# A change to a kernel

A Trainium2 kernel in raw Bass. Each change is traced through the code before it is run; then its result is given, and at the end why.

## The inputs

From the reference program:

~~~python
D_MODEL = 1024
BATCH = 1
SEQ = 512
DEPTH = 2
HEAD_DIM = 64
SB_HEADS = D_MODEL // HEAD_DIM
SW_Q_HEADS = D_MODEL // HEAD_DIM
SW_KV_HEADS = max(1, SW_Q_HEADS // 8)
SW_GROUP = SW_Q_HEADS // SW_KV_HEADS
SW_IN = (SW_Q_HEADS + 2 * SW_KV_HEADS) * HEAD_DIM
WINDOW = 128
BLOCK = 128
ROPE_THETA = 500000.0
ROT_DIM = HEAD_DIM // 4
D_FF = ((8 * D_MODEL // 3 + 255) // 256) * 256
N_MIXERS = 2
N_SB_LAYERS = (DEPTH + 1) // 2
N_SW_LAYERS = DEPTH // 2
EPS = 1e-6
GRID_W = 64
CTX_LEN = 256
A_HEADS = D_MODEL // (2 * HEAD_DIM)
A_WIDTH = A_HEADS * 2 * HEAD_DIM
A_IN_WIDTH = 4 * A_WIDTH
B_HEADS = D_MODEL // HEAD_DIM
B_KV_HEADS = 4
B_GROUP = B_HEADS // B_KV_HEADS
B_WIDTH = B_HEADS * HEAD_DIM
B_KV_WIDTH = B_KV_HEADS * HEAD_DIM
B_IN_WIDTH = 2 * B_WIDTH + 2 * B_KV_WIDTH
MIX_WIDTH = A_WIDTH
Q_BLOCK = 128
BAND = Q_BLOCK + 2 * WINDOW
ROPE_THETA_2 = 10000.0
NORM_EPS = 1e-6
SUBLN_EPS = 1e-5
NEG_INF = -1e30
ATTN_SCALE = HEAD_DIM ** -0.5
N_B_LAYERS = DEPTH // 2
def setup_inputs(seed=0):
    out = dict(first_inputs(seed))
    for name, value in second_inputs(seed + 1).items():
        if name != "x":
            out[name + "_2"] = value
    return out
def setup_inputs(seed=0):
    import zlib
    import numpy as np
    out = dict(_drawn_inputs(seed))
    spreads = {}
    factors = {'sw_q_gain': 8.0,
     'sw_k_gain': 8.0,
     'sw_sinks': 8.0,
     'b_mod_2': 5.761,
     'norm_g_2': 6.971,
     'a_lambda_q1_2': 7.677,
     'a_lambda_k1_2': 8.0,
     'a_subln_g_2': 8.0,
     'b_sink_2': 8.0,
     'final_g_2': 2.732}
    for name, (base, spread) in spreads.items():
        noise = np.random.default_rng([zlib.crc32(name.encode()), seed]).standard_normal(out[name].shape)
        drawn = base * np.exp(spread * noise) if base else spread * noise
        out[name] = __import__('jax').numpy.asarray(drawn.astype(out[name].dtype))
    for name, factor in factors.items():
        out[name] = (out[name] * factor).astype(out[name].dtype)
    return out
~~~

## The kernel

This version passes the check below. Parts that the changes do not touch are left out, as marked.

~~~python
from collections import namedtuple
from contextlib import ExitStack
import numpy as np
import concourse.bass as bass
from concourse import mybir
ALU = mybir.AluOpType
ACT = mybir.ActivationFunctionType
AX_X = mybir.AxisListType.X
F32 = mybir.dt.float32
F32R = mybir.dt.float32r
I32 = mybir.dt.int32
P = 128
D_MODEL = 1024
KT = D_MODEL // P
SEQ = 512
NBLK = SEQ // P
CTX = 256
KEYS = CTX + SEQ
HEAD = 64
# ... lines 20 to 23 left out
SCALE = HEAD ** -0.5
SLOTS = 4
RAWS = 2
START = 1
# ... lines 28 to 35 left out
F_IDENT, F_ROT_SW, F_ROT_AX, F_HEADMEAN, F_MEAN1024, F_MEAN128, F_DUP0, F_DUP1 = range(8)
R_IDENT, R_UPPER, R_ONES, R_SW_PREV, R_CAUSAL, R_B_PREV = range(6)
N_F, N_R = 8, 6
def record(**fields):
    return namedtuple("record", fields)(**fields)
def shape_constants():
    r = np.arange(P)
    row, col = r[:, None], r[None, :]
# ... lines 44 to 68 left out
    rot = (500000.0 ** (-np.arange(0, 16, 2, dtype=np.float64) / 16)).astype(np.float32)
# ... lines 70 to 95 left out
        st = Stage(kind, self.slot0, list(self.uses), **kw)
# ... lines 97 to 99 left out
        st.loop_slot0, st.loop_uses = self.slot0, list(self.uses)
# ... lines 101 to 103 left out
        st.before = dict(self.numbers)
        st.n = {name: self.numbers[name] for name in count}
        for name in count:
            self.numbers[name] += 1
        st.end_slot0, st.end_uses = self.slot0, list(self.uses)
        self.stages.append(st)
def half(st, t, it=0):
    slot = (st.slot0 + t) % SLOTS
    return slot, st.uses[slot] + t // SLOTS + it
def loop_half(st, t, it):
    slot = (st.loop_slot0 + t) % SLOTS
    return slot, st.loop_uses[slot] + it
# ... lines 116 to 134 left out
    norm(48, mod=True, layer=0)
    norm(48, mod=True, layer=0, who="c")
    plan.stage("diff", fixed=4, times=8)
    plan.stage("out", lead=8, w="o0", gated=True, layer=0, ctx=True, count=("res", "cres"))
    norm(56, mod=True, layer=1)
    norm(56, mod=True, layer=1, who="c")
    plan.stage("band", lead=4, fixed=2, times=8)
    plan.stage("out", lead=8, w="o1", gated=True, layer=1, count=("res",))
    norm(64, who="final")
    plan.stage("end")
    return plan
def build_program(nc, a, y_out, debug_after=None, debug_out=None):
    plan = make_plan()
    stages = plan.stages if debug_after is None else plan.stages[:debug_after]
    for st, following in zip(plan.stages, plan.stages[1:] + [None]):
        st.next_kind = following.kind if following else None
# ... lines 151 to 161 left out
             "o0": tiled(a["w_o_2"][0]), "o1": tiled(a["w_o_2"][1])}
    with ExitStack() as ctx:
        def sb(name, shape, dt=F32):
            return ctx.enter_context(nc.sbuf_tensor(name, shape, dt))
        def sem(name):
            return ctx.enter_context(nc.semaphore(name))
        x = sb("x", [P, KT, SEQ])
        xc = sb("xc", [P, KT, CTX])
        act_h, act_l = sb("act_h", [P, KT, SEQ], F32R), sb("act_l", [P, KT, SEQ], F32R)
        raw = sb("raw", [P, RAWS, 1024])
        wh, wl = sb("wh", [P, SLOTS, 1024], F32R), sb("wl", [P, SLOTS, 1024], F32R)
        tmp = sb("tmp", [P, 6, SEQ])
        ssq_c = sb("ssq_c", [P, CTX])
# ... lines 175 to 184 left out
        nlam = sb("nlam", [P, 4])
# ... lines 186 to 188 left out
        st_nm, st_den = sb("st_nm", [P, 2, 4]), sb("st_den", [P, 2, 4])
        def scoped(*tensors):
            with ExitStack() as local:
                return [local.enter_context(nc.sbuf_tensor(n, s, d)) for n, s, d in tensors]
# ... lines 193 to 206 left out
        def windowed(tag, ctx_len, kvs, width):
            keys = ctx_len + SEQ
            names = ["o_h", "o_l", "kdup", "kd_h", "kd_l", "vtok", "vz_h", "vz_l", "q_h", "q_l", "pr",
                     "pt_h", "pt_l", "gs"]
            got = scoped(*[(f"{tag}_{n}", s, d) for n, s, d in (
# ... lines 212 to 214 left out
                ("vz_h", [P, keys // P, 192], F32R), ("vz_l", [P, keys // P, 192], F32R),
                ("q_h", [P, SEQ], F32R), ("q_l", [P, SEQ], F32R),
                ("pr", [P, 2, width], F32),
                ("pt_h", [P, 2, width], F32R), ("pt_l", [P, 2, width], F32R),
                ("gs", [P, 2, SEQ], F32))])
            return record(**dict(zip(names, got)), keys=keys, ctx_len=ctx_len, kvs=kvs)
# ... lines 221 to 234 stand in the diff
        def fconst(i):
            return kf[:, i * P:(i + 1) * P]
        def f32(ap):
            return ap.bitcast(F32)
        def v_of_pair(t):
            return t[:, :, :].rearrange("p b (e n) -> p b e n", n=HEAD)[:, :, 0:4:3, :]
# ... lines 241 to 243 left out
        def by(engine, names, prefix=""):
            got = [sem(prefix + name) for name in names.split()]
            counted[engine] += got
            return got[0] if len(got) == 1 else got
        def family(prefix, **names):
            return {name: by(engine, name, prefix + "_")
                    for engine, listed in names.items() for name in listed.split()}
# ... lines 251 to 259 left out
        xf_done, xlo_done = by("dve", "xf_done xlo_done")
# ... lines 261 to 266 left out
        setup_in, small, tables = sem("setup_in"), sem("small"), sem("tables")
# ... lines 268 to 274 left out
        shared = family("w", pool="zero", pe="dup vtr rot hm sc tr pvd",
                        act="kdc kdh vf vzh qh oh es kc gs qf sqf lnq rr pe pth",
                        dve="kdl vtok vzl ql ol den og t2 rc rp qn mx nm pn ptl rc0")
        totals = {0: "kc gs og", 1: "vf vtr vtok", 2: "zero dup kdc", 4: "kdh kdl",
                  KT: "vzh vzl qh ql oh ol", KT + 1: "qf rot t2 rc rp sqf hm lnq rr qn",
                  2 * KT * NBLK: "sc mx nm pn rc0 den es pe tr pth ptl pvd"}
        totals = {name: total for total, names in totals.items() for name in names.split()}
        zeros = record(**dict.fromkeys(totals, START))
        W = {"sw": record(**shared, base=zeros),
             "bw": record(**shared, base=record(**{name: START + totals[name] for name in totals}))}
        A = record(**family("a", pe="vtr oms rot sc tr pvd",
                   act="qh kh vf vh gsc osq osqc or_ orc fh oln qf pe pth",
                   dve="ql kl vl rc1 pn0 on onc og ogc fl t2 rc rp mx nm pn ptl rc0"), base=zeros)
        def load(sp, src, slot, n, partner, own=0):
            sp.wait_ge(lo_done[slot], START + own)
            if partner is not None:
                sp.wait_ge(lo_done[partner[0]], START + partner[1])
            if not isinstance(n, int) and isinstance(partner[1], int):
                sp.wait_ge(lo_done[slot], START + n)
            dst = raw[:, slot % RAWS, :]
            if len(src.shape) == 3:
                dst = dst.rearrange("p (k n) -> p k n", k=src.shape[1])
            sp.dma_start(dst, src).then_inc(landed[slot], 16)
        def split_hi(act, slot, n):
            act.wait_ge(landed[slot], 16 * n + 16)
            act.wait_ge(product[slot], START + n)
            act.activation(wh[:, slot, :], raw[:, slot % RAWS, :], ACT.Copy).then_inc(hi_done[slot], 1)
        def split_lo(dve, slot, n):
            dve.wait_ge(hi_done[slot], START + n + 1)
            dve.tensor_tensor(wl[:, slot, :], raw[:, slot % RAWS, :], f32(wh[:, slot, :]),
                              ALU.subtract).then_inc(lo_done[slot], 1)
        def three_pass(pe, bank, w_lo, w_hi, r_lo, r_hi, start, stop, skip=False):
            pe.matmul(bank, w_lo, r_hi, start=start, stop=False, skip_group_check=skip)
            pe.matmul(bank, w_hi, r_lo, start=False, stop=False, skip_group_check=skip)
            return pe.matmul(bank, w_hi, r_hi, start=False, stop=stop, skip_group_check=skip)
        def project(pe, slot, n, bank, rh, rl, norm=None, ctx_args=None, ks=range(KT)):
            if 0 in ks:
                pe.wait_ge(lo_done[slot], START + n + 1)
            for k in ks:
                if norm is not None:
                    pe.wait_ge(xlo_done, START + 8 * norm + k + 1)
                last = three_pass(pe, bank, wtile(wl, slot, k), wtile(wh, slot, k), rl[:, k, :],
                                  rh[:, k, :], k == 0, k == KT - 1)
            if ctx_args is not None:
                cbank, ch, cl = ctx_args
                for k in ks:
                    last = three_pass(pe, cbank, wtile(wl, slot, k), wtile(wh, slot, k), cl[:, k, :],
# ... lines 322 to 324 left out
        def square(act, st, n, who="x"):
# ... lines 326 to 333 left out
        def add_square(pool, st, n, who="x"):
            sq, acc, w = (sq_done, acc_done, SEQ) if who == "x" else (csq_done, cacc_done, CTX)
            dst = tmp[:, 4, :] if who == "x" else ssq_c[:, :]
# ... lines 337 to 346 left out
        def ring_partner(st, t, it=0):
# ... lines 348 to 432 left out
        def _(pool):
# ... lines 434 to 453 left out
            for st in stages:
# ... lines 455 to 471 left out
                if st.kind == "sw":
                    pool.dma_start(tmp[:, 4, :].bitcast(I32), a["positions"].to_broadcast([P, SEQ])).then_inc(tables, 16)
                if st.kind in ("diff", "band"):
                    if st.kind == "diff":
                        pool.wait_ge(xlo_done, START + 8 * st.before["norm"])
                    pool.dma_start(tmp[:, 4:6, :], a["axial_table"]).then_inc(tables, 16)
# ... lines 478 to 482 left out
        def pieces(tiles):
            got = []
            for n, (tile, _) in enumerate(tiles):
                if got and n % 4 and got[-1][1] + got[-1][2] == tile:
                    got[-1][2] += 1
# ... lines 488 to 493 stand in the diff
        def run_chunks(engine, chunk):
            with engine.Fori(0, 3) as i:
                for u in range(2):
# ... lines 497 to 500 left out
        def _(pe):
            start(pe, "pe")
            def transposes(bank, src, n):
                for b in range(n):
                    last = pe.transpose(psf[:, bank * SEQ + b * P:bank * SEQ + (b + 1) * P],
                                        src(b), fconst(F_IDENT))
                return last
# ... lines 508 to 518 left out
            def modulation(st):
                pe.wait_ge(sc_done, 1)
                pe.wait_ge(consts_done, 3)
                for l in range(2):
                    with pe.Fori(0, 6) as i:
                        for t in range(4):
# ... lines 525 to 527 left out
                            bank = psf[:, bass.ds(i * 8 + 48 * l + 2 * t, 2)]
                            for k in range(KT):
                                last = three_pass(pe, bank, wtile(wl, slot, k), wtile(wh, slot, k),
                                                  sc_l[:, k, :], sc_h[:, k, :], k == 0, k == KT - 1)
                            last.then_inc(product[slot], 1)
            def norm(st):
# ... lines 534 to 582 left out
                def scores(i, e):
                    pe.wait_ge(B.ql, START + i + 1)
                    pe.wait_ge(B.kl, START + i + 1)
                    pe.wait_ge(B.zout, START + i * 2 + e)
                    pe.wait_ge(B.sub0, START + i * 2 + e)
                    r = slice(HEAD * e, HEAD * e + HEAD)
                    for j in range(NBLK):
                        last = three_pass(pe, psf[:, zoff[j]:zoff[j] + SEQ - j * P],
                                          sbk_l[r, j * P:(j + 1) * P], sbk_h[r, j * P:(j + 1) * P],
                                          sbq_l[r, j * P:], sbq_h[r, j * P:], True, True)
                    last.then_inc(B.z, 1)
# ... lines 594 to 647 left out
            def rope_rotate(w, job, rot, rot_bank, normed):
                if normed:
                    pe.wait_ge(w.qn, job + 1 + w.base.qn)
                else:
                    pe.wait_ge(w.qf, job + 1 + w.base.qf)
                pe.matmul(ps[:, rot_bank, :], fconst(rot), tmp[:, 0, :], start=True,
                          stop=True).then_inc(w.rot, 1)
            def rope(w, job, rot, ms_bank, rot_bank, normed):
                if normed:
                    rope_mean(w, job, ms_bank)
                rope_rotate(w, job, rot, rot_bank, normed)
            def window(st, w, cfg, tiles_of, normed):
# ... lines 660 to 712 left out
                def transposed(c, k):
                    pe.wait_ge(w.pn, c * STEPS + k + 1 + w.base.pn)
                    pe.wait_ge(w.ptl, c * STEPS + k + w.base.ptl)
                    transposes(4, lambda b: cfg.pr[:, k % 2, b * P:(b + 1) * P],
                               len(tiles_of(k // 2))).then_inc(w.tr, 1)
                def values(c, k):
                    j, e = divmod(k, 2)
                    tiles = tiles_of(j)
                    pe.wait_ge(w.ptl, c * STEPS + k + 1 + w.base.ptl)
                    if k == 0:
                        pe.wait_ge(w.vzl, c + 1 + w.base.vzl)
                        pe.wait_ge(w.ol, c + w.base.ol)
                    for b, (tile, _) in enumerate(tiles):
                        v = slice(HEAD * (1 - e), HEAD * (1 - e) + P)
                        last = three_pass(pe, ps[:, 7, j * P:(j + 1) * P], cfg.vz_l[:, tile, v],
                                          cfg.vz_h[:, tile, v], cfg.pt_l[:, e, b * P:(b + 1) * P],
                                          cfg.pt_h[:, e, b * P:(b + 1) * P],
                                          e == 0 and b == 0, e == 1 and b == len(tiles) - 1)
                    last.then_inc(w.pvd, 1)
# ... lines 732 to 765 left out
                rope(w, cfg.kvs // 2, rot, 5, 6, normed)
                if has_ctx:
                    gate(0)
# ... lines 769 to 830 stand in the diff
                        pe.wait_ge(xup_done, START + i * 4 + (8 * r + t - 3))
                        if st.ctx:
                            pe.wait_ge(cup_done, START + i * 4 + (8 * st.n["cres"] + t - 3))
                        project(pe, *half(st, t, i), ps[:, t, :], oh, ol,
                                ctx_args=(ps[:, 4 + t, 0:CTX], actc_h, actc_l) if st.ctx else None)
            def end():
                pe.wait_ge(xf_done, START + 8 * stages[-1].before["norm"])
# ... lines 838 to 857 left out
                    window(st, W["bw"], bw, band_tiles, False)
# ... lines 859 to 863 left out
        def _(act):
# ... lines 865 to 1014 left out
            def rope(w, job, bank, normed, slot, n, used=None):
                act.wait_ge(product[slot], START + n + 1)
                act.wait_ge(w.rp, job + w.base.rp)
                if used is not None:
                    act.wait_ge(*used)
                act.activation(tmp[:, 0, :], ps[:, bank, :], ACT.Copy).then_inc(w.qf, 1)
                if normed:
                    act.activation(tmp[:, 1, :], ps[:, bank, :], ACT.Square).then_inc(w.sqf, 1)
# ... lines 1023 to 1027 left out
            def window(st, w, cfg, tiles_of, normed):
# ... lines 1029 to 1067 left out
                def exponentials(c, k):
                    n, e, W = c * STEPS + k, k % 2, len(tiles_of(k // 2)) * P
                    act.wait_ge(w.nm, n + 1 + w.base.nm)
                    act.wait_ge(w.tr, c * STEPS + max(k - 1, 0) + w.base.tr)
                    act.activation(cfg.pr[:, e, 0:W], psf[:, 1024 * e:1024 * e + W], ACT.Exp,
                                   bias=st_nm[:, 0, e:e + 1], scale=SCALE,
                                   accum_out=st_den[:, 0, e:e + 1]).then_inc(w.pe, 1)
                    act.activation(st_den[:, 1, e:e + 1], sinks[:, which, bass.ds(c * 2 + e, 1)], ACT.Exp,
                                   bias=st_nm[:, 0, e:e + 1]).then_inc(w.es, 1)
# ... lines 1077 to 1088 left out
                def chunk(i, u, more_queries):
# ... lines 1090 to 1120 left out
                    if has_ctx:
                        act.wait_ge(w.og, 1 + w.base.og)
                        act.wait_ge(w.og, c + 1 + w.base.og)
                        act.activation(cfg.o_h[:, c, :], tmp[:, 1, :], ACT.Copy).then_inc(w.oh, 1)
                    else:
                        act.wait_ge(w.pvd, 1 + w.base.pvd)
                        act.wait_ge(w.pvd, c * STEPS + STEPS + w.base.pvd)
                        act.activation(cfg.o_h[:, c, :], ps[:, 7, :], ACT.Copy).then_inc(w.oh, 1)
# ... lines 1129 to 1132 left out
                if has_ctx:
                    split_hi(act, *loop_half(st, 0, 1))
                    gate(0, 0)
# ... lines 1136 to 1181 stand in the diff
                    act.activation(tmp[:, 0, :], ps[:, 0, :], ACT.Ln, bias=eps_t[:, 1:2]).then_inc(w.oln, 1)
                    act.activation(tmp[:, 1, 0:CTX], ps[:, 1, 0:CTX], ACT.Ln, bias=eps_t[:, 1:2]).then_inc(w.oln, 1)
# ... lines 1184 to 1194 stand in the diff
                    if n < 6 or more(st):
                        split_hi(act, *half(st, n + 2))
                    square(act, st, n)
# ... lines 1198 to 1201 left out
            def end():
                for b in range(NBLK):
                    act.wait_ge(etr_done, 2 * b + 1)
                    act.activation(yrows[:, b, 0:SEQ], ps[:, 2 * b, :], ACT.Copy).then_inc(rows_out, 1)
# ... lines 1206 to 1222 left out
                    window(st, W["bw"], bw, band_tiles, False)
# ... lines 1224 to 1228 left out
        def _(dve):
# ... lines 1230 to 1235 left out
            def setup():
# ... lines 1237 to 1239 left out
                for col, value in enumerate((EPS, SUBLN_EPS, float(np.pi / 2), 1.0)):
                    last = dve.memset(eps_t[:, col:col + 1], value)
# ... lines 1242 to 1356 left out
            def stick_breaking(st):
# ... lines 1358 to 1374 left out
                def diagonals(t, which, op, before, g, done):
                    dve.wait_ge(before, START + g + 1)
                    for j, col in enumerate((0, 512, 1024, 896)):
                        last = dve.tensor_tensor(t[:, col:col + P], t[:, col:col + P], diag[:, which, :], op)
# ... lines 1379 to 1396 left out
                def pair(i, nxt):
# ... lines 1398 to 1416 left out
                    dve.tensor_tensor(o_l[:, i, :], ps[:, 5, :], f32(o_h[:, i, :]), ALU.subtract).then_inc(B.ol, 1)
# ... lines 1418 to 1424 left out
                with dve.Fori(0, 7) as i:
                    pair(i, True)
                pair(7, False)
            def rope_scale(w, job, gain):
# ... lines 1429 to 1435 stand in the diff
                dve.tensor_tensor(tmp[:, 3, :], ps[:, rot_bank, :], tmp[:, 5, :], ALU.mult).then_inc(w.t2, 1)
# ... lines 1437 to 1443 stand in the diff
                link(dve.tensor_copy(t5, t4.bitcast(I32)))
                link(dve.tensor_scalar(t5, t5, inv_freq[:, 0:1], None, ALU.mult))
                link(dve.tensor_scalar(t0, t5, float(1 / (2 * np.pi)), ROUND, ALU.mult, ALU.add))
                link(dve.tensor_scalar(t0, t0, ROUND, None, ALU.subtract))
# ... lines 1448 to 1451 left out
            def window(st, w, cfg, tiles_of, normed):
# ... lines 1453 to 1455 left out
                dve.wait_ge(xlo_done, START + 8 * st.before["norm"])
# ... lines 1457 to 1475 left out
                def maximum(c, k):
                    n, e, W = c * STEPS + k, k % 2, len(tiles_of(k // 2)) * P
                    dve.wait_ge(w.sc, n + 1 + w.base.sc)
                    dve.tensor_reduce(st_den[:, 1, 2 + e:3 + e], psf[:, 1024 * e:1024 * e + W],
                                      AX_X, ALU.max, negate=True).then_inc(w.mx, 1)
# ... lines 1481 to 1509 left out
                def chunk(i, u, more_queries):
# ... lines 1511 to 1550 left out
                    dve.wait_ge(w.pvd, c * STEPS + STEPS + w.base.pvd)
                    if has_ctx:
                        dve.tensor_tensor(tmp[:, 1, :], ps[:, 7, :], cfg.gs[:, u, :], ALU.mult).then_inc(w.og, 1)
                        dve.wait_ge(w.oh, c + 1 + w.base.oh)
                        dve.tensor_tensor(cfg.o_l[:, c, :], tmp[:, 1, :], f32(cfg.o_h[:, c, :]),
                                          ALU.subtract).then_inc(w.ol, 1)
                    else:
                        dve.wait_ge(w.oh, c + 1 + w.base.oh)
                        dve.tensor_tensor(cfg.o_l[:, c, :], ps[:, 7, :], f32(cfg.o_h[:, c, :]),
                                          ALU.subtract).then_inc(w.ol, 1)
                dve.wait_ge(w.zero, 2 + w.base.zero)
                if normed:
                    rope_scale(w, cfg.kvs // 2, vec[:, 89:90])
                query(0)
                if has_ctx:
                    split_lo(dve, *loop_half(st, 0, 1))
# ... lines 1567 to 1639 stand in the diff
                for n in range(KT):
                    if n < 6 or more(st):
                        split_lo(dve, *half(st, n + 2))
                    residual(st, n, n % 4, mod[:, st.layer, 16 + n, 0:1] if st.gated else 1.0, *half(st, n))
# ... lines 1644 to 1665 left out
                    window(st, W["bw"], bw, band_tiles, False)
# ... lines 1667 to 1687 left out
~~~

## The check

Each version is built for the chip and then run in the instruction-level simulator with its race detector on. The run must end, and the outputs must be finite and agree with the reference within bounds. A version can fail by a data race, a semaphore race, a deadlock, NaN or inf, wrong values, a read of memory that it has not written, or a refusal by the build. The simulator fills memory that was never written with NaN and refuses most reads of bytes that still belong to an earlier tile.

## Change 1, to the kernel above

~~~diff
--- before.py
+++ after.py
@@ -221,14 +221,14 @@
         sw = windowed("sw", 0, 2, 256)
         bw = windowed("bw", CTX, 4, 640)
         actc_h, actc_l = scoped(("actc_h", [P, KT, CTX], F32R), ("actc_l", [P, KT, CTX], F32R))
-        (_, _, ao_h, ao_l, oc, aq_h, aq_l, ak_h, ak_l, av_h, av_l, apr, apt_h, apt_l) = scoped(
+        (_, _, ao, oc, aq, ak, av, ag, aq_h, aq_l, ak_h, ak_l, av_h, av_l, apr, apt_h, apt_l) = scoped(
             ("a_pad_h", [P, KT, CTX], F32R), ("a_pad_l", [P, KT, CTX], F32R),
-            ("ao_h", [P, KT, SEQ], F32R), ("ao_l", [P, KT, SEQ], F32R), ("oc", [P, KT, CTX], F32),
+            ("ao", [P, KT, SEQ], F32), ("oc", [P, KT, CTX], F32),
+            ("aq", [P, KEYS], F32), ("ak", [P, KEYS], F32), ("av", [P, KEYS], F32), ("ag", [P, KEYS], F32),
             ("aq_h", [P, KEYS], F32R), ("aq_l", [P, KEYS], F32R),
             ("ak_h", [P, KEYS], F32R), ("ak_l", [P, KEYS], F32R),
-            ("av_h", [P, KEYS // P, P], F32R), ("av_l", [P, KEYS // P, P], F32R),
-            ("apr", [P, 2, KEYS], F32),
-            ("apt_h", [P, KEYS // P, P], F32R), ("apt_l", [P, KEYS // P, P], F32R))
+            ("av_h", [P, KEYS], F32R), ("av_l", [P, KEYS], F32R),
+            ("apr", [P, 2, KEYS], F32), ("apt_h", [P, KEYS], F32R), ("apt_l", [P, KEYS], F32R))
         (yt, yrows) = scoped(("yt", [P, KT, SEQ], F32), ("yrows", [P, NBLK, D_MODEL], F32))
         ps = ctx.enter_context(nc.psum_tensor("ps", [P, 8, SEQ], F32))
         psf = ps[:, :, :].rearrange("p b f -> p (b f)")
@@ -488,6 +488,10 @@
                 else:
                     got.append([n * P, tile, 1])
             return got
+        DIFF_BANKS = ((ps[:, 3, :], ps[:, 4, 0:CTX]), (ps[:, 5, :], ps[:, 6, CTX:]),
+                      (ps[:, 3, :], ps[:, 4, 0:CTX]), (ps[:, 5, :], ps[:, 6, CTX:]))
+        DIFF_STEPS = 6
+        DIFF_GAPS = ((2, 2), (2, 2), (4, 2), (4, 2), (4, 2), (4, 2))
         STEPS = 2 * NBLK
         def next_chunk(i, u):
             return (i * 2 + 1, i, 1) if u == 0 else (i * 2 + 2, i + 1, 0)
@@ -769,62 +773,87 @@
                 run_chunks(pe, chunk)
             def differential(st):
                 w = A
-                pe.wait_ge(xlo_done, START + 8 * st.before["norm"])
-                with pe.Fori(0, 8) as h:
-                    pe.wait_ge(w.fl, START + h)
-                    for t in range(4):
-                        project(pe, *loop_half(st, t, h), ps[:, t, :], act_h, act_l,
-                                ctx_args=(ps[:, 4 + t, 0:CTX], actc_h, actc_l))
-                    rope(w, h * 2, F_ROT_AX, None, 0, False)
-                    rope(w, h * 2 + 1, F_ROT_AX, None, 1, False)
+                def unit(h, t, ks):
+                    if 0 in ks:
+                        pe.wait_ge(*((w.vf, START + h), (w.gsc, START + h), (w.rp, START + 2 * h + 1),
+                                     (w.rp, START + 2 * h + 2))[t])
+                    bank, ctx_bank = DIFF_BANKS[t]
+                    project(pe, *loop_half(st, t, h), bank, act_h, act_l,
+                            ctx_args=(ctx_bank, actc_h, actc_l), ks=ks)
+                def rotate(h, t):
+                    rope_rotate(w, 2 * h + t, F_ROT_AX, (3, 5)[t], False)
+                def scores(h, j):
+                    if j == 0:
+                        pe.wait_ge(w.ql, START + h + 1)
+                        pe.wait_ge(w.kl, START + h + 1)
+                        pe.wait_ge(w.vl, START + h + 1)
+                    else:
+                        pe.wait_ge(w.ptl, START + h * DIFF_STEPS + j)
+                    q = slice(j * P, (j + 1) * P)
+                    for e in range(2):
+                        r = slice(HEAD * e, HEAD * e + HEAD)
+                        cuts = (0, CTX) if j < 2 else (0, CTX, KEYS) if e else (0, SEQ, KEYS)
+                        for c0, c1 in zip(cuts, cuts[1:]):
+                            last = three_pass(pe, psf[:, KEYS * e + c0:KEYS * e + c1], aq_l[r, q], aq_h[r, q],
+                                              ak_l[r, c0:c1], ak_h[r, c0:c1], True, True)
+                    last.then_inc(w.sc, 1)
+                def transposed(h, j):
+                    pe.wait_ge(w.pn, START + h * DIFF_STEPS + j + 1)
+                    transposes(0, lambda b: apr[:, 0, b * P:(b + 1) * P], 2 if j < 2 else 6).then_inc(w.tr, 1)
+                def values(h, j):
+                    nt = 2 if j < 2 else 6
+                    pe.wait_ge(w.ptl, START + h * DIFF_STEPS + j + 1)
+                    if j == 0:
+                        pe.wait_ge(w.gsc, START + h + 1)
+                        pe.wait_ge(w.on, START + h)
+                        pe.wait_ge(w.onc, START + h)
+                    dst = ps[:, 6, j * P:(j + 1) * P] if j < 2 else ps[:, 7, (j - 2) * P:(j - 1) * P]
+                    for b in range(nt):
+                        t = slice(b * P, (b + 1) * P)
+                        last = three_pass(pe, dst, av_l[:, t], av_h[:, t], apt_l[:, t], apt_h[:, t],
+                                          b == 0, b == nt - 1)
+                    last.then_inc(w.pvd, 1)
+                def head(h, more_heads):
+                    todo = [(t, k) for t in range(4) for k in range(KT)]
+                    def gap(n):
+                        if more_heads:
+                            part, rest = todo[:n], todo[n:]
+                            todo[:] = rest
+                            for t in range(4):
+                                ks = [k for t2, k in part if t2 == t]
+                                if ks:
+                                    unit(h + 1, t, ks)
                     pe.wait_ge(w.vf, START + h + 1)
-                    vf = apr[:, :, :].rearrange("p a b -> p (a b)")
-                    transposes(2, lambda b: vf[:, b * P:(b + 1) * P], 2)
-                    for b in range(2, 6):
-                        last = pe.transpose(psf[:, 6 * SEQ + (b - 2) * P:6 * SEQ + (b - 1) * P],
-                                            vf[:, b * P:(b + 1) * P], fconst(F_IDENT))
-                    last.then_inc(w.vtr, 1)
-                    pe.wait_ge(w.ql, START + h + 1)
-                    pe.wait_ge(w.kl, START + h + 1)
-                    pe.wait_ge(w.vl, START + h + 1)
-                    pe.wait_ge(w.gsc, START + h + 1)
-                    def scores(j):
-                        if j:
-                            pe.wait_ge(w.pe, START + h * 12 + 2 * j)
-                        keys = CTX if j < 2 else KEYS
-                        for e in range(2):
-                            r = slice(HEAD * e, HEAD * e + HEAD)
-                            for c0 in range(0, keys, SEQ):
-                                n = min(SEQ, keys - c0)
-                                last = three_pass(pe, psf[:, 1024 * e + c0:1024 * e + c0 + n],
-                                                  aq_l[r, j * P:(j + 1) * P], aq_h[r, j * P:(j + 1) * P],
-                                                  ak_l[r, c0:c0 + n], ak_h[r, c0:c0 + n], True, True)
-                        last.then_inc(w.sc, 1)
-                    def values(j):
-                        nt = 2 if j < 2 else 6
-                        pe.wait_ge(w.pn, START + h * 6 + j + 1)
-                        pe.wait_ge(w.ptl, START + h * 6 + j)
-                        transposes(4, lambda b: apr[:, 0, b * P:(b + 1) * P], nt).then_inc(w.tr, 1)
-                        pe.wait_ge(w.ptl, START + h * 6 + j + 1)
-                        dst = ps[:, 6, j * P:(j + 1) * P] if j < 2 else ps[:, 7, (j - 2) * P:(j - 1) * P]
-                        for b in range(nt):
-                            last = three_pass(pe, dst, av_l[:, b, :], av_h[:, b, :], apt_l[:, b, :],
-                                              apt_h[:, b, :], b == 0, b == nt - 1)
-                        last.then_inc(w.pvd, 1)
-                    scores(0)
-                    for j in range(6):
-                        if j < 5:
-                            scores(j + 1)
-                        values(j)
-                    pe.wait_ge(w.osq, START + h + 1)
+                    pe.wait_ge(w.oln, START + 2 * h)
+                    transposes(0, lambda b: av[:, b * P:(b + 1) * P], 6).then_inc(w.vtr, 1)
+                    scores(h, 0)
+                    for j in range(DIFF_STEPS):
+                        gap(DIFF_GAPS[j][0])
+                        transposed(h, j)
+                        if more_heads and j in (2, 3):
+                            rotate(h + 1, j - 2)
+                        gap(DIFF_GAPS[j][1])
+                        if j + 1 < DIFF_STEPS:
+                            scores(h, j + 1)
+                        values(h, j)
                     pe.wait_ge(w.osqc, START + h + 1)
                     pe.matmul(ps[:, 0, :], fconst(F_MEAN128), tmp[:, 0, :], start=True, stop=True)
                     pe.matmul(ps[:, 1, 0:CTX], fconst(F_MEAN128), tmp[:, 1, 0:CTX], start=True,
                               stop=True).then_inc(w.oms, 1)
+                pe.wait_ge(xlo_done, START + 8 * st.before["norm"])
+                unit(0, 0, range(KT))
+                unit(0, 1, range(KT))
+                rotate(0, 0)
+                rotate(0, 1)
+                unit(0, 2, range(KT))
+                unit(0, 3, range(KT))
+                with pe.Fori(0, 7) as h:
+                    head(h, True)
+                head(7, False)
             def out_projection(st):
                 r = st.n["res"]
                 oh, ol, ready, count = {"sb": (o_h, o_l, B.ol, 8), "sw": (sw.o_h, sw.o_l, W["sw"].ol, 8),
-                                        "o0": (ao_h, ao_l, A.fl, 8 + 8), "o1": (bw.o_h, bw.o_l, W["bw"].ol, 8 + 8)}[st.w]
+                                        "o0": (act_h, act_l, A.fl, 8 + 8), "o1": (bw.o_h, bw.o_l, W["bw"].ol, 8 + 8)}[st.w]
                 pe.wait_ge(ready, START + count)
                 with pe.Fori(0, 2) as i:
                     for t in range(4):
@@ -1136,46 +1165,53 @@
                 run_chunks(act, chunk)
             def differential(st):
                 w = A
-                vf = apr[:, :, :].rearrange("p a b -> p (a b)")
-                with act.Fori(0, 8) as h:
-                    split_hi(act, *loop_half(st, 2, h))
-                    split_hi(act, *loop_half(st, 3, h))
-                    for t, (fh, done) in enumerate(((aq_h, w.qh), (ak_h, w.kh))):
-                        rope(w, h * 2 + t, t, False, *loop_half(st, t, h))
-                        act.activation(fh[:, 0:CTX], ps[:, 4 + t, 0:CTX], ACT.Copy).then_inc(done, 1)
-                        act.wait_ge(w.rp, START + h * 2 + (t + 1))
-                        act.activation(fh[:, CTX:KEYS], tmp[:, 3, :], ACT.Copy).then_inc(done, 1)
-                        split_hi(act, *loop_half(st, t, h + 1))
-                    slot, n = loop_half(st, 2, h)
+                def taken(h, t):
+                    bank, ctx_bank = DIFF_BANKS[t]
+                    slot, n = loop_half(st, t, h)
                     act.wait_ge(product[slot], START + n + 1)
-                    act.activation(vf[:, 0:CTX], ps[:, 6, 0:CTX], ACT.Copy)
-                    act.activation(vf[:, CTX:KEYS], ps[:, 2, :], ACT.Copy).then_inc(w.vf, 1)
+                    if t < 2:
+                        act.wait_ge((w.ql, w.kl)[t], START + h)
+                        act.activation((aq, ak)[t][:, 0:CTX], ctx_bank, ACT.Copy)
+                        act.wait_ge(w.rp, START + 2 * h + t)
+                        act.activation(tmp[:, 0, :], bank, ACT.Copy).then_inc(w.qf, 1)
+                    else:
+                        act.wait_ge(w.vtr, START + h)
+                        act.activation(av[:, 0:CTX], ctx_bank, ACT.Copy)
+                        act.activation(av[:, CTX:KEYS], bank, ACT.Copy).then_inc(w.vf, 1)
+                def exponentials(h, j):
+                    W = CTX if j < 2 else KEYS
+                    act.wait_ge(w.nm, START + h * DIFF_STEPS + j + 1)
+                    act.wait_ge(w.tr, START + h * DIFF_STEPS + j)
+                    for e in range(2):
+                        act.activation(apr[:, e, 0:W], psf[:, KEYS * e:KEYS * e + W], ACT.Exp,
+                                       bias=st_nm[:, 0, e:e + 1], scale=SCALE,
+                                       accum_out=st_den[:, 0, e:e + 1]).then_inc(w.pe, 1)
+                def head(h, more_heads):
+                    act.wait_ge(w.sc, START + h * DIFF_STEPS)
+                    act.wait_ge(w.rp, START + 2 * h + 2)
+                    act.activation(aq_h[:, :], aq[:, :], ACT.Copy).then_inc(w.qh, 1)
+                    act.activation(ak_h[:, :], ak[:, :], ACT.Copy).then_inc(w.kh, 1)
                     act.wait_ge(w.vtr, START + h + 1)
-                    act.activation(av_h[:, 0:2, :].rearrange("p a b -> p (a b)"), ps[:, 2, 0:CTX], ACT.Copy)
-                    act.activation(av_h[:, 2:6, :].rearrange("p a b -> p (a b)"), ps[:, 6, :],
-                                   ACT.Copy).then_inc(w.vh, 1)
+                    act.wait_ge(w.pvd, START + h * DIFF_STEPS)
+                    act.activation(av_h[:, :], psf[:, 0:KEYS], ACT.Copy).then_inc(w.vh, 1)
                     slot, n = loop_half(st, 3, h)
                     act.wait_ge(product[slot], START + n + 1)
-                    act.activation(tmp[:, 2, :], ps[:, 3, :], ACT.Silu)
-                    act.activation(ssq_c[:, :], ps[:, 7, 0:CTX], ACT.Silu).then_inc(w.gsc, 1)
-                    def max_exp(j):
+                    act.wait_ge(w.ogc, START + h)
+                    act.activation(ag[:, 0:CTX], DIFF_BANKS[3][1], ACT.Silu)
+                    act.activation(ag[:, CTX:KEYS], DIFF_BANKS[3][0], ACT.Silu).then_inc(w.gsc, 1)
+                    for j in range(DIFF_STEPS):
                         W = CTX if j < 2 else KEYS
-                        act.wait_ge(w.nm, START + h * 6 + j + 1)
-                        act.wait_ge(w.tr, START + h * 6 + j)
-                        for e in range(2):
-                            act.activation(apr[:, e, 0:W], psf[:, 1024 * e:1024 * e + W], ACT.Exp,
-                                           bias=st_nm[:, 0, e:e + 1], scale=SCALE,
-                                           accum_out=st_den[:, 0, e:e + 1]).then_inc(w.pe, 1)
-                    max_exp(0)
-                    for j in range(6):
-                        nt = 2 if j < 2 else 6
-                        act.wait_ge(w.tr, START + h * 6 + j + 1)
-                        act.wait_ge(w.pvd, START + h * 6 + j)
-                        act.activation(apt_h[:, 0:nt, :].rearrange("p a b -> p (a b)"),
-                                       psf[:, 4 * SEQ:4 * SEQ + nt * P], ACT.Copy).then_inc(w.pth, 1)
-                        if j < 5:
-                            max_exp(j + 1)
-                    act.wait_ge(w.pvd, START + h * 6 + 6)
+                        exponentials(h, j)
+                        if more_heads and j in (2, 3, 4):
+                            taken(h + 1, j - 2)
+                        act.wait_ge(w.tr, START + h * DIFF_STEPS + j + 1)
+                        act.wait_ge(w.pvd, START + h * DIFF_STEPS + j)
+                        act.activation(apt_h[:, 0:W], psf[:, 0:W], ACT.Copy).then_inc(w.pth, 1)
+                        if more_heads and j < 2:
+                            split_hi(act, *loop_half(st, 2 + j, h + 1))
+                        if more_heads and j >= 4:
+                            split_hi(act, *loop_half(st, j - 4, h + 2))
+                    act.wait_ge(w.pvd, START + h * DIFF_STEPS + DIFF_STEPS)
                     act.activation(tmp[:, 0, :], ps[:, 7, :], ACT.Square).then_inc(w.osq, 1)
                     act.activation(tmp[:, 1, 0:CTX], ps[:, 6, 0:CTX], ACT.Square).then_inc(w.osqc, 1)
                     act.wait_ge(w.oms, START + h + 1)
@@ -1184,11 +1220,19 @@
                     act.wait_ge(w.oln, START + h * 2 + 2)
                     act.activation(tmp[:, 0, :], tmp[:, 0, :], ACT.Exp, scale=-0.5).then_inc(w.or_, 1)
                     act.activation(tmp[:, 1, 0:CTX], tmp[:, 1, 0:CTX], ACT.Exp, scale=-0.5).then_inc(w.orc, 1)
-                    act.wait_ge(w.og, START + 1)
-                    act.wait_ge(w.og, START + h + 1)
-                    act.activation(ao_h[:, h, :], tmp[:, 3, :], ACT.Copy).then_inc(w.fh, 1)
+                split_hi(act, *loop_half(st, 2, 0))
+                split_hi(act, *loop_half(st, 3, 0))
+                taken(0, 0)
+                taken(0, 1)
+                split_hi(act, *loop_half(st, 0, 1))
+                split_hi(act, *loop_half(st, 1, 1))
+                taken(0, 2)
+                with act.Fori(0, 7) as h:
+                    head(h, True)
+                head(7, False)
                 for k in range(KT):
                     act.wait_ge(w.ogc, START + 8)
+                    act.activation(act_h[:, k, :], ao[:, k, :], ACT.Copy).then_inc(w.fh, 1)
                     act.activation(actc_h[:, k, :], oc[:, k, :], ACT.Copy).then_inc(w.fh, 1)
             def out_projection(st):
                 for n in range(KT):
@@ -1429,7 +1473,7 @@
                 dve.wait_ge(w.rr, job + 1 + w.base.rr)
                 dve.scalar_tensor_tensor(tmp[:, 0, :], tmp[:, 0, :], gain, tmp[:, 2, :], ALU.mult,
                                          ALU.mult).then_inc(w.qn, 1)
-            def rope(w, job, rot_bank, split=None):
+            def rope(w, job, rot_bank, split=None, dst=tmp[:, 3, :]):
                 dve.wait_ge(w.rot, job + 1 + w.base.rot)
                 if split is not None:
                     dve.wait_ge(*split)
@@ -1437,7 +1481,7 @@
                 dve.tensor_tensor(tmp[:, 0, :], tmp[:, 0, :], tmp[:, 4, :], ALU.mult).then_inc(w.rc, 1)
                 dve.wait_ge(w.t2, job + 1 + w.base.t2)
                 dve.wait_ge(w.rc, job + 1 + w.base.rc)
-                dve.tensor_tensor(tmp[:, 3, :], tmp[:, 3, :], tmp[:, 0, :], ALU.add).then_inc(w.rp, 1)
+                dve.tensor_tensor(dst, tmp[:, 3, :], tmp[:, 0, :], ALU.add).then_inc(w.rp, 1)
             def angles():
                 dve.wait_ge(tables, 16)
                 t4, t5, t0 = tmp[:, 4, :], tmp[:, 5, :], tmp[:, 0, :]
@@ -1567,73 +1611,78 @@
                 run_chunks(dve, chunk)
             def differential(st):
                 w = A
-                dve.wait_ge(tables, 16 * 2)
-                with dve.Fori(0, 8) as h:
-                    split_lo(dve, *loop_half(st, 2, h))
-                    split_lo(dve, *loop_half(st, 3, h))
-                    for t, (fh, fl, hi, done) in enumerate(((aq_h, aq_l, w.qh, w.ql), (ak_h, ak_l, w.kh, w.kl))):
-                        dve.wait_ge(hi, START + h * 2 + 1)
-                        dve.tensor_tensor(fl[:, 0:CTX], ps[:, 4 + t, 0:CTX], f32(fh[:, 0:CTX]), ALU.subtract)
-                        rope(w, h * 2 + t, t, ((w.fl, START + h), (w.ql, START + h + 1))[t])
-                        dve.wait_ge(hi, START + h * 2 + 2)
-                        dve.tensor_tensor(fl[:, CTX:KEYS], tmp[:, 3, :], f32(fh[:, CTX:KEYS]),
-                                          ALU.subtract).then_inc(done, 1)
-                        split_lo(dve, *loop_half(st, t, h + 1))
+                def rotated(h, t):
+                    rope(w, 2 * h + t, (3, 5)[t], ((w.ql, w.kl)[t], START + h), (aq, ak)[t][:, CTX:KEYS])
+                def maximum(h, j):
+                    W = CTX if j < 2 else KEYS
+                    n = h * DIFF_STEPS + (j + 1)
+                    dve.wait_ge(w.sc, START + n)
+                    dve.tensor_reduce(st_den[:, 1, 2:4], psf[:, 0:2 * KEYS].rearrange("p (e n) -> p e n", e=2)[:, :, 0:W],
+                                      AX_X, ALU.max, negate=True).then_inc(w.mx, 1)
+                    dve.wait_ge(w.mx, START + n)
+                    dve.tensor_scalar(st_nm[:, 0, 0:2], st_den[:, 1, 2:4], SCALE, None, ALU.mult).then_inc(w.nm, 1)
+                def combine(h, j):
+                    W = CTX if j < 2 else KEYS
+                    n = h * DIFF_STEPS + (j + 1)
+                    dve.wait_ge(w.pe, START + 2 * n)
+                    dve.reciprocal(st_nm[:, 0, 2:4], st_den[:, 0, 0:2]).then_inc(w.rc0, 1)
+                    dve.wait_ge(w.rc0, START + n)
+                    dve.tensor_scalar(st_nm[:, 1, 2:3], st_nm[:, 0, 3:4], nlam[:, 3:4], None,
+                                      ALU.mult).then_inc(w.rc1, 1)
+                    dve.wait_ge(w.rc1, START + n)
+                    dve.tensor_scalar(apr[:, 1, 0:W], apr[:, 1, 0:W], st_nm[:, 1, 2:3], None,
+                                      ALU.mult).then_inc(w.pn0, 1)
+                    dve.wait_ge(w.pn0, START + n)
+                    dve.scalar_tensor_tensor(apr[:, 0, 0:W], apr[:, 0, 0:W], st_nm[:, 0, 2:3],
+                                             apr[:, 1, 0:W], ALU.mult, ALU.add).then_inc(w.pn, 1)
+                def head(h, more_heads):
+                    dve.wait_ge(w.qh, START + h + 1)
+                    dve.tensor_tensor(aq_l[:, :], aq[:, :], f32(aq_h[:, :]), ALU.subtract).then_inc(w.ql, 1)
+                    dve.wait_ge(w.kh, START + h + 1)
+                    dve.tensor_tensor(ak_l[:, :], ak[:, :], f32(ak_h[:, :]), ALU.subtract).then_inc(w.kl, 1)
                     dve.wait_ge(w.vh, START + h + 1)
-                    dve.tensor_tensor(av_l[:, 0:2, :].rearrange("p a b -> p (a b)"), ps[:, 2, 0:CTX],
-                                      f32(av_h[:, 0:2, :].rearrange("p a b -> p (a b)")), ALU.subtract)
-                    dve.tensor_tensor(av_l[:, 2:6, :].rearrange("p a b -> p (a b)"), ps[:, 6, :],
-                                      f32(av_h[:, 2:6, :].rearrange("p a b -> p (a b)")),
-                                      ALU.subtract).then_inc(w.vl, 1)
-                    def maximum(j):
+                    dve.tensor_tensor(av_l[:, :], psf[:, 0:KEYS], f32(av_h[:, :]), ALU.subtract).then_inc(w.vl, 1)
+                    maximum(h, 0)
+                    for j in range(DIFF_STEPS):
                         W = CTX if j < 2 else KEYS
-                        dve.wait_ge(w.sc, START + h * 6 + (j + 1))
-                        dve.tensor_reduce(st_den[:, 1, 2:4],
-                                          psf[:, 0:2048].rearrange("p (e n) -> p e n", e=2)[:, :, 0:W],
-                                          AX_X, ALU.max, negate=True).then_inc(w.mx, 1)
-                        dve.wait_ge(w.mx, START + h * 6 + (j + 1))
-                        dve.tensor_scalar(st_nm[:, 0, 0:2], st_den[:, 1, 2:4], SCALE, None, ALU.mult).then_inc(w.nm, 1)
-                    def combine(j):
-                        W = CTX if j < 2 else KEYS
-                        n = h * 6 + (j + 1)
-                        dve.wait_ge(w.pe, START + h * 12 + 2 * (j + 1))
-                        dve.reciprocal(st_nm[:, 0, 2:4], st_den[:, 0, 0:2]).then_inc(w.rc0, 1)
-                        dve.wait_ge(w.rc0, START + n)
-                        dve.tensor_scalar(st_nm[:, 1, 2:3], st_nm[:, 0, 3:4], nlam[:, 3:4], None,
-                                          ALU.mult).then_inc(w.rc1, 1)
-                        dve.wait_ge(w.rc1, START + n)
-                        dve.tensor_scalar(apr[:, 1, 0:W], apr[:, 1, 0:W], st_nm[:, 1, 2:3], None,
-                                          ALU.mult).then_inc(w.pn0, 1)
-                        dve.wait_ge(w.pn0, START + n)
-                        dve.scalar_tensor_tensor(apr[:, 0, 0:W], apr[:, 0, 0:W], st_nm[:, 0, 2:3],
-                                                 apr[:, 1, 0:W], ALU.mult, ALU.add).then_inc(w.pn, 1)
-                    maximum(0)
-                    for j in range(6):
-                        nt = 2 if j < 2 else 6
-                        combine(j)
-                        dve.wait_ge(w.pth, START + h * 6 + (j + 1))
-                        dve.tensor_tensor(apt_l[:, 0:nt, :].rearrange("p a b -> p (a b)"),
-                                          psf[:, 4 * SEQ:4 * SEQ + nt * P],
-                                          f32(apt_h[:, 0:nt, :].rearrange("p a b -> p (a b)")),
+                        combine(h, j)
+                        dve.wait_ge(w.pth, START + h * DIFF_STEPS + (j + 1))
+                        dve.tensor_tensor(apt_l[:, 0:W], psf[:, 0:W], f32(apt_h[:, 0:W]),
                                           ALU.subtract).then_inc(w.ptl, 1)
-                        if j < 5:
-                            maximum(j + 1)
+                        if more_heads:
+                            if j < 2:
+                                split_lo(dve, *loop_half(st, 2 + j, h + 1))
+                            elif j < 4:
+                                rotated(h + 1, j - 2)
+                            else:
+                                split_lo(dve, *loop_half(st, j - 4, h + 2))
+                        if j + 1 < DIFF_STEPS:
+                            maximum(h, j + 1)
                     dve.wait_ge(w.or_, START + h + 1)
                     dve.scalar_tensor_tensor(tmp[:, 3, :], ps[:, 7, :], gain_a[:, 0:1], tmp[:, 0, :], ALU.mult,
                                              ALU.mult).then_inc(w.on, 1)
                     dve.wait_ge(w.orc, START + h + 1)
                     dve.scalar_tensor_tensor(tmp[:, 1, CTX:2 * CTX], ps[:, 6, 0:CTX], gain_a[:, 0:1],
                                              tmp[:, 1, 0:CTX], ALU.mult, ALU.mult).then_inc(w.onc, 1)
-                    dve.wait_ge(w.gsc, START + h + 1)
                     dve.wait_ge(w.on, START + h + 1)
-                    dve.tensor_tensor(tmp[:, 3, :], tmp[:, 3, :], tmp[:, 2, :], ALU.mult).then_inc(w.og, 1)
+                    dve.tensor_tensor(ao[:, h, :], tmp[:, 3, :], ag[:, CTX:KEYS], ALU.mult).then_inc(w.og, 1)
                     dve.wait_ge(w.onc, START + h + 1)
-                    dve.tensor_tensor(oc[:, h, :], tmp[:, 1, CTX:2 * CTX], ssq_c[:, :], ALU.mult).then_inc(w.ogc, 1)
-                    dve.wait_ge(w.fh, START + h + 1)
-                    dve.tensor_tensor(ao_l[:, h, :], tmp[:, 3, :], f32(ao_h[:, h, :]),
+                    dve.tensor_tensor(oc[:, h, :], tmp[:, 1, CTX:2 * CTX], ag[:, 0:CTX], ALU.mult).then_inc(w.ogc, 1)
+                dve.wait_ge(tables, 16 * 2)
+                split_lo(dve, *loop_half(st, 2, 0))
+                split_lo(dve, *loop_half(st, 3, 0))
+                rotated(0, 0)
+                rotated(0, 1)
+                split_lo(dve, *loop_half(st, 0, 1))
+                split_lo(dve, *loop_half(st, 1, 1))
+                with dve.Fori(0, 7) as h:
+                    head(h, True)
+                head(7, False)
+                for k in range(KT):
+                    dve.wait_ge(w.fh, START + 2 * k + 1)
+                    dve.tensor_tensor(act_l[:, k, :], ao[:, k, :], f32(act_h[:, k, :]),
                                       ALU.subtract).then_inc(w.fl, 1)
-                for k in range(KT):
-                    dve.wait_ge(w.fh, START + 8 + k + 1)
+                    dve.wait_ge(w.fh, START + 2 * k + 2)
                     dve.tensor_tensor(actc_l[:, k, :], oc[:, k, :], f32(actc_h[:, k, :]),
                                       ALU.subtract).then_inc(w.fl, 1)
             def out_projection(st):
~~~

### Trace

1. The diff, hunk by hunk.
- SBUF overlay: `ao_h/ao_l` become one F32 `ao`; new F32 `aq, ak, av, ag` of [P, KEYS]; `av_*`, `apt_*` become flat.
- `DIFF_BANKS` (banks 3 and 4 low; 5 and 6 high), `DIFF_STEPS`, `DIFF_GAPS`.
- PE `differential`: next head's projections are spread over the current head; scores in banks 0 to 2, transposes in 0 and 1, values in 6 low and 7. `out_projection` "o0" reads `act_h, act_l`.
- ACT: `taken`, `exponentials`, `head`, splits moved, final copies to `act_h` and `actc_h`.
- DVE `rope` gains `dst`; `differential` restructured to match.

2. Space, per partition after the 16 KiB pads. Old: 32 + 8 + 12 + 6 + 6 + 6 = 70 KiB. New: 16 + 8 + 12 + 12 + 6 + 6 + 6 = 66 KiB. The overlay shrinks. The unpacking has 17 targets for 17 tuples.

3. Gaps. `DIFF_GAPS` sums 4+4+6+6+6+6 = 32 = 4 units of 8 k. Unit 0 ends at j=1. Unit 1 takes k0-5 at j=2 and k6,7 in the first gap of j=3, where unit 2 opens with k0,1. Unit 2 ends in the first gap of j=4; unit 3 runs from the second gap of j=4 to the end of j=5. The end of `project`, where `product` is incremented, is left out; `ks` already existed.

4. Can an open projection group lose its bits to another start in its bank? Banks 3, 4 and 5 receive only units and rotations. `rotate(h+1,0)` writes bank 3 at j=2, between units 0 and 2; `rotate(h+1,1)` writes bank 5 after unit 1 closes. Bank 6 high is open for unit 1 at j=2,3 and for unit 3 at j=4,5; values write bank 6 only at j=0,1, then bank 7. No two groups are open in one bank.

5. Bank reuse by units of h+1. Unit 0 waits `w.vf, START + h+1`, so ACT has read banks 3 and 4. Unit 1 waits `w.gsc` for head h, so banks 5 and 6 high are read. Unit 2 waits `rp` at START+2(h+1)+1, which rotation job 2(h+1) reaches; that job needed `qf`, issued after the bank 4 copy on ACT. Unit 3 waits one more. Each reader is covered.

6. Scores geometry. e=0, j≥2: columns 0-512 and 512-768; e=1: 768-1024 and 1024-1536. No matmul crosses a bank. `maximum` views `psf[:, 0:1536]` as two runs of 768 and takes W of each, agreeing. For j<2 the two parts are 0-256 and 768-1024.

7. Bank 1 now gets rows 0-63 (e=0, columns 512-768) and then rows 64-127 (e=1, columns 768-1024) back to back, where `1024 * e` had kept the halves in different banks. The Trainium skill's PSUM page says that different row tiles may not access one bank at once and that software must synchronise them. No wait stands between these two. This is a real exposure on the chip. Whether the simulator overlaps two matmuls of one queue is not printed. The tensor engine page has matmuls starting and completing in program order, yet the same page gives row tiles running concurrently, so order alone does not close it. It remains a risk.

8. Score banks against their readers. `transposed(h,j)` waits `pn`, which follows both `pe` increments, so banks 0 and 1 are free of exponentials. `scores(h,j+1)` waits `ptl` at h*6+j+1, and DVE issued that after `pth`; both evacuations are done. At head start the V transposes wait `oln, START + 2*h`, both Ln reads of the previous head. `scores(h,0)` waits `vl`, after ACT's `vh`. ACT and DVE never share these banks: `nm` precedes Exp, `pth` precedes the subtraction.

9. Bank 6 between engines. ACT reads the high half for `ag`, after `ogc, START + h`, so DVE's `onc` read of the low half in the previous head is over; PE's `values(h,0)` waits `gsc`, `on` and `onc`. At the end ACT squares bank 6 after all six `pvd`, when unit 3 has already been issued and completed on the same in-order PE. Closed.

10. Is `aq[:, 0:CTX]` read on ACT without a fence? It carries no increment, but the following `tmp[:, 0, :]` copy increments `qf`, and `aq_h` waits `rp, START + 2*h + 2`, reached only through `rot`, which waited `qf`. ACT is strict FIFO, so `qf` covers the earlier copy. The upper part comes from DVE `rope` with `dst`, and the same `rp` covers it.

11. Overwrites. `aq` and `ak` for h+1 wait `ql`/`kl` at START+h+1 on ACT and on DVE. `aq_h` waits `sc` at START+6h; `aq_l` follows through `qh`. `av_h` waits `pvd` at 6h. `av` waits `vtr`. `apt_h` waits `pvd`. `apr` waits `tr`. `ag` waits `ogc`.

12. Does the rotation's `tmp[:, 0, :]` collide with the norm at the head's end? `taken(h+1,0)` follows `ogc, START + h` in ACT's head, so the old `on` read is done. The Square follows `pvd` of step 5, and PE had passed unit 3's `rp` wait, hence both ropes are finished. `tmp[:, 3, :]` is touched only by DVE here; `og` waits `on` before reading it. `tmp[:, 1]` is guarded by the same `ogc`.

13. Head 0 order: PE waits `xlo_done`, runs units 0 and 1, then rotations. ACT splits slots 2 and 3, then `taken(0,0)`, `taken(0,1)`; the second waits `rp` START+1. DVE splits, then rotates. Units 2 and 3 wait those `rp` values. No circle.

14. Splits. Slots 2,3: trip 0, then h+1 = 1..7. Slots 0,1: trip 1, then h+2 = 2..8. The old loop gave the same series and order, on ACT and DVE alike, so the shared raw pair keeps its turns. `split_hi` of slot 0 at j=4 waits unit 0 of h+1, finished at j=1; slot 1 at j=5 waits unit 1, finished at j=3. Head 7 splits nothing.

15. Circle at j=2..4? ACT does Exp(2), then `taken(h+1,0)`, whose product exists, then waits `tr(2)`. PE issues `transposed(2)` from `pn(2)`, then the rotation from `qf`. DVE finishes `ptl(2)`, rotates, then `maximum(3)`. At j=3 PE's unit 2 wants that rotation, which precedes `maximum(3)` on DVE; unit 1 ends before `transposed(3)`, so `taken(h+1,1)` is satisfied. At j=4 unit 2 ends before `transposed(4)`. Progress holds.

16. Final copies. `act_h` is overwritten after `ogc` START+8, long after the last unit read it. `fh` counts 2k+1 and 2k+2 match the DVE waits; `fl` ends at START+16, the count that `out_projection` waits. The next norm needs residuals of all eight tiles, each after its product, before replacing `act_h`. Its detailed waits are left out.

17. Forecast: no fault certain on every schedule was found. The riskiest new access is bank 1 shared by two row halves in step 7; only PE's program order stands there, so a bank conflict is the main way to fail. For the cross-engine reuse, `pe.wait_ge(w.ptl, START + h * DIFF_STEPS + j)` closes the score banks. A pass is more likely.

Verdict before the run: it passes the check (chance of passing: 69 in 100).

### Result

The version failed with a data race.

~~~text
PsumBankConflict: PSUM bank conflict (core 0): PE WRITE(ps) and the earlier PE WRITE(ps) both use PSUM bank 1, partitions 0-31, and nothing orders them: the earlier instruction is PE instruction #10534 and engine PE is only synchronized with PE instructions through #10516. PSUM collision: two Tensor Engine matmuls from different row tiles (stationary operands at SBUF partitions 0 and 64, tiling mode 64x128) write the same PSUM bank quadrant (partitions 0-127 and 0-127) without ordering. The PE array runs different row tiles of one tiling mode concurrently; on trn2 this is NRT error 1004 (PSUM_COLLISION) at 4 or more fp32 columns per matmul and silently wrong sums at 1-2 columns.
Prior Instruction I-5065 :  PE Matmult out=[dt.float32@ps_set+512:[[4096, 128], [1, 256]]] in=[dt.float32r@ak_h_set+512:[[768, 64], [1, 256]], dt.float32r@aq_h_set+256:[[768, 64], [1, 128]]] start_tensor_calc=False stop_tensor_calc=True tile_size=(64, 128) tile_position=(0, 0) 
Current Instruction I-5066 :  PE Matmult out=[dt.float32@ps_set+768:[[4096, 128], [1, 256]]] in=[dt.float32r@ak_h_set+49152:[[768, 64], [1, 256]], dt.float32r@aq_l_set+49408:[[768, 64], [1, 128]]] start_tensor_calc=True stop_tensor_calc=False tile_size=(64, 128) tile_position=(64, 0) 
~~~

## Trying a fix

Step 7 found this: I-5065, e=0's last pass into `ps` 512-768, and I-5066, e=1's first pass into 768-1024, share bank 1 from row tiles 0 and 64. PE needs a completion wait between the halves; banks 3 and up are taken, so moving is worse.

~~~diff
--- before.py
+++ after.py
@@ -792,4 +792,6 @@
                     q = slice(j * P, (j + 1) * P)
                     for e in range(2):
+                        if e:
+                            pe.wait_ge(w.sc, START + h * (2 * DIFF_STEPS) + (2 * j + 1))
                         r = slice(HEAD * e, HEAD * e + HEAD)
                         cuts = (0, CTX) if j < 2 else (0, CTX, KEYS) if e else (0, SEQ, KEYS)
@@ -797,5 +799,5 @@
                             last = three_pass(pe, psf[:, KEYS * e + c0:KEYS * e + c1], aq_l[r, q], aq_h[r, q],
                                               ak_l[r, c0:c1], ak_h[r, c0:c1], True, True)
-                    last.then_inc(w.sc, 1)
+                        last.then_inc(w.sc, 1)
                 def transposed(h, j):
                     pe.wait_ge(w.pn, START + h * DIFF_STEPS + j + 1)
@@ -1188,5 +1190,5 @@
                                        accum_out=st_den[:, 0, e:e + 1]).then_inc(w.pe, 1)
                 def head(h, more_heads):
-                    act.wait_ge(w.sc, START + h * DIFF_STEPS)
+                    act.wait_ge(w.sc, START + h * (2 * DIFF_STEPS))
                     act.wait_ge(w.rp, START + 2 * h + 2)
                     act.activation(aq_h[:, :], aq[:, :], ACT.Copy).then_inc(w.qh, 1)
@@ -1617,5 +1619,5 @@
                     W = CTX if j < 2 else KEYS
                     n = h * DIFF_STEPS + (j + 1)
-                    dve.wait_ge(w.sc, START + n)
+                    dve.wait_ge(w.sc, START + 2 * n)
                     dve.tensor_reduce(st_den[:, 1, 2:4], psf[:, 0:2 * KEYS].rearrange("p (e n) -> p e n", e=2)[:, :, 0:W],
                                       AX_X, ALU.max, negate=True).then_inc(w.mx, 1)
~~~

Each half of `scores` now increments `w.sc`, and e=1 starts only after e=0's last matmul has completed, so bank 1 has one row tile at a time. The count becomes 12 per head; DVE waits 2n and ACT 12h, and the next step's e=0 stands behind `ptl`. No space or semaphore is added. The remaining risks are a left-out line that counts `A.sc` and a second fault behind this one; a pass is likelier. Chance of passing: 80 in 100.

The patched version passed the check.

The pass bears out the cause; no patched version was run on a chip. The patch cures the fault but orders a little too much: at j < 2 the halves lie in banks 0 and 1, and at j ≥ 2 e=1's bank 2 cut needs no wait.

## Why change 1 failed

The rule that decides is in the message and on the Trainium skill's PSUM page: different row tiles may not write one bank and quadrant together, and software must order them. Before the change, `1024 * e` kept e=0 in banks 0-1 and e=1 in banks 2-3, so no wait was needed. A chip would be harmed: that page measured the collision error at four or more fp32 columns, and here there are 256.

The trace in hindsight. Step 7 had the pair and said that "order alone does not close it", then left it as "It remains a risk". Step 17 found "no fault certain on every schedule" and forecast a pass.

The assumption was that the simulator might not overlap two matmuls of one queue. The tensor engine page cited in step 7 has row tiles running concurrently, so starting and completing in order does not keep two writes apart.

The printed lines settle it: `r = slice(HEAD * e, HEAD * e + HEAD)` makes two row tiles, the cuts put both in bank 1, and the change had no `pe.wait_ge` inside the `e` loop. Every head meets this four times, at j = 2 to 5, whatever the schedule. Step 17 rightly called it the riskiest access, but it should have forecast a failure. "Not printed" was weak ground for a pass, because the rule quoted in that step already called for a wait.

Steps 3 and 16 hold: the gaps sum to 32, and `fh` and `fl` match their waits. The patched version passed with those lines untouched, so the run shows no second fault behind the first.

To carry over. When a change moves matmul outputs in PSUM, compute the bank and quadrants that each matmul writes and the SBUF start row of its operands. Writes of two row tiles of one tiling mode to one bank and quadrant must be ordered by a wait, directly or through another engine, or by an explicit drain, because PE program order does not separate them; writes to different banks need no such order.
